# A change to a kernel

A Trainium2 kernel in Tile. Each change is traced through the code before it is run; then its result is given, and at the end why.

## The inputs

From the reference program:

~~~python
D_MODEL = 1024
BATCH = 1
SEQ = 512
DEPTH = 1
CHUNK = 64
EPS = 1e-6
D_A = D_MODEL
CONV_A = 3
D_B = D_MODEL
LRU_HEADS = 16
LRU_BW = D_B // LRU_HEADS
CONV_B = 4
LRU_C = 8.0
D_C = D_MODEL
RWKV_HEAD = 64
RWKV_HEADS = D_C // RWKV_HEAD
R_W = 64
R_A = 64
R_V = 32
R_G = 128
LNX_EPS = RWKV_HEAD * 1e-5
D_FF = 4 * D_MODEL
N_BRANCH = 3
COLS_A = 3 * D_A
COLS_B = 2 * D_B
COLS_GATE = N_BRANCH * D_MODEL
COLS_C = 3 * D_C + R_W + R_A + R_G
N_IN = COLS_A + COLS_B + COLS_GATE + COLS_C
kernel_name = "hybrid_conv_rglru_rwkv7_block"
_drawn_inputs = setup_inputs
def setup_inputs(seed: int = 0) -> dict:
    key = jax.random.key(seed)
    ks = iter(jax.random.split(key, 48))
    L = DEPTH
    def nrm(shape, scale):
        return jax.random.normal(next(ks), shape, jnp.float32) * scale
    def uni(shape, lo, hi):
        return jax.random.uniform(next(ks), shape, jnp.float32, lo, hi)
    rad = uni((L, D_B), 0.9, 0.999)
    lru_a_param = jnp.log(jnp.expm1(-jnp.log(rad)))
    LV = max(L - 1, 0)
    return {
        "x": nrm((BATCH, SEQ, D_MODEL), 1.0),
        "norm1_g": 1.0 + nrm((L, D_MODEL), 0.05),
        "w_in": nrm((L, D_MODEL, N_IN), D_MODEL ** -0.5),
        "merge_b": nrm((L, COLS_GATE), 0.01),
        "conv_a_w": nrm((L, CONV_A, D_A), CONV_A ** -0.5),
        "lru_conv_w": nrm((L, CONV_B, D_B), CONV_B ** -0.5),
        "lru_conv_b": nrm((L, D_B), 0.01),
        "lru_wa": nrm((L, LRU_HEADS, LRU_BW, LRU_BW), LRU_BW ** -0.5),
        "lru_ba": nrm((L, D_B), 0.01),
        "lru_wi": nrm((L, LRU_HEADS, LRU_BW, LRU_BW), LRU_BW ** -0.5),
        "lru_bi": nrm((L, D_B), 0.01),
        "lru_a_param": lru_a_param,
        "rwkv_mu": uni((L, COLS_C), 0.0, 1.0),
        "rwkv_w0": uni((L, D_C), -6.0, 1.0),
        "rwkv_w2": nrm((L, R_W, D_C), 0.1 * R_W ** -0.5),
        "rwkv_a0": nrm((L, D_C), 0.1),
        "rwkv_a2": nrm((L, R_A, D_C), 0.1 * R_A ** -0.5),
        "rwkv_g2": nrm((L, R_G, D_C), R_G ** -0.5),
        "rwkv_kk": 0.85 + nrm((L, D_C), 0.05),
        "rwkv_ka": 1.0 + nrm((L, D_C), 0.05),
        "rwkv_rk": nrm((L, RWKV_HEADS, RWKV_HEAD), 0.1),
        "rwkv_lnx_g": 1.0 + nrm((L, D_C), 0.05),
        "rwkv_lnx_b": nrm((L, D_C), 0.01),
        "rwkv_v0": 1.0 + nrm((LV, D_C), 0.1),
        "rwkv_v1": nrm((LV, D_MODEL, R_V), D_MODEL ** -0.5),
        "rwkv_v2": nrm((LV, R_V, D_C), 0.1 * R_V ** -0.5),
        "w_out": nrm((L, D_MODEL, D_MODEL), D_MODEL ** -0.5),
        "norm2_g": 1.0 + nrm((L, D_MODEL), 0.05),
        "mlp_w1": nrm((L, D_MODEL, D_FF), D_MODEL ** -0.5),
        "mlp_w2": nrm((L, D_FF, D_MODEL), D_FF ** -0.5),
        "final_g": 1.0 + nrm((D_MODEL,), 0.05),
    }
def setup_inputs(seed=0):
    import zlib
    import numpy as np
    out = dict(_drawn_inputs(seed))
    spreads = {}
    factors = {'merge_b': 8.0,
     'lru_conv_b': 8.0,
     'lru_ba': 173.692,
     'lru_bi': 64.0,
     'rwkv_w2': 8.0,
     'rwkv_a0': 5.036,
     'rwkv_a2': 5.255,
     'rwkv_kk': 4.772,
     'rwkv_ka': 4.207,
     'rwkv_lnx_g': 4.028,
     'rwkv_lnx_b': 29.548}
    for name, (base, spread) in spreads.items():
        noise = np.random.default_rng([zlib.crc32(name.encode()), seed]).standard_normal(out[name].shape)
        drawn = base * np.exp(spread * noise) if base else spread * noise
        out[name] = __import__('jax').numpy.asarray(drawn.astype(out[name].dtype))
    for name, factor in factors.items():
        out[name] = (out[name] * factor).astype(out[name].dtype)
    return out
~~~

## The kernel

This version passes the check below. Parts that the changes do not touch are left out, as marked.

~~~python
from contextlib import ExitStack
import numpy as np
import concourse.bass as bass
import concourse.tile as tile
from concourse import mybir
from concourse._compat import with_exitstack
F32 = mybir.dt.float32
F32R = mybir.dt.float32r
I32 = mybir.dt.int32
AF = mybir.ActivationFunctionType
ALU = mybir.AluOpType
AX = mybir.AxisListType.X
PSUM = bass.MemoryType.PSUM
DRAM = bass.MemoryType.DRAM
P = 128
OFF, OFFS, OFFP = 160, 20, 30
CP, CPV, CPI, CPC, CPN = 150, 20, 0, 20, 5
HOT = 6000
N_LA, N_TT, NINV, NG_T, N_LOAD = 8, 1, 24, 4, 6
N_KRV = 22
FILL = {1: (4, 13, 5), 2: (36, 13, 5), 3: (4, 13, 5)}
R0, R1, R2, R3 = 0.85, 0.8, 0.85, 1.6
NWARM = 2
NL, AHEAD = 3, 4
NPAIR, NPS = 16, 8
S = 512
AL, ALM = 256, 2048
D = 1024
KT = 8
NG = 4
NC = 8
L = 64
FF = 4096
NF = FF // P
EPS = 1e-6
LNX_EPS = 64e-5
CW = 0.6065306597126334
GELU_C = 1.5957691216057308
RSQ = 1597463007.0
PAR_N = ["mu_k", "mu_r", "kk", "ka", "rk", "w0", "a0"]
PAR_Q = ["ba", "bi", "mga", "mgb", "mgc", "mu_v", "ca0", "ca1", "ca2", "lc0", "lc1", "lc2", "lc3",
         "lcb", "ap", "lg", "lb"]
PAR = PAR_N + PAR_Q + ["n1", "n2"]
PI = {n: i for i, n in enumerate(PAR)}
HEADS = tuple((x, h) for x in range(8) for h in (1, 0))
def perm_q(q):
    g, h = q // 2, q % 2
    return np.concatenate([np.arange(64) + 64 * (4 * g + 2 * jj + h) for jj in range(2)])
PERM = np.concatenate([perm_q(q) for q in range(8)])
C_B, C_C, C_X, C_XB, C_GB, C_GA = 0, 1024, 2048, 3072, 4096, 5120
C_R, C_K, C_V, C_LR = 8192, 9216, 10240, 11264
def chunk_plan():
    cols, names = [], {}
    def add(name, c):
        names[name] = len(cols)
        cols.append(c)
    nat = lambda base, j: base + np.arange(128) + 128 * j
    per = lambda base, q: base + perm_q(q)
    add(("lr", 0), C_LR + np.arange(128))
    add(("lr", 1), C_LR + 128 + np.arange(128))
    for g in range(NG):
        for jj in range(2):
            add(("k", 2 * g + jj), nat(C_K, 2 * g + jj))
            add(("r", 2 * g + jj), nat(C_R, 2 * g + jj))
        for h in range(2):
            add(("v", 2 * g + h), per(C_V, 2 * g + h))
    for q in range(8):
        for nm, base in (("c", C_C), ("x", C_X), ("b", C_B), ("ga", C_GA), ("xb", C_XB),
                         ("gb", C_GB), ("gatb", C_GA + 1024), ("gc", C_GA + 2048)):
            add((nm, q), per(base, q))
    return cols, names
COLS, CN = chunk_plan()
@with_exitstack
def block_kernel(ctx, tc, xt, win, par, mulr, sw, wout, w1, w2, fg, cst, eyes, out):
    nc = tc.nc
    v, ac, gp, pe, sy = nc.vector, nc.scalar, nc.gpsimd, nc.tensor, nc.sync
    def tt(o, a, b, op):
        return v.tensor_tensor(out=o, in0=a, in1=b, op=op)
    def stt(o, a, s, b, op0, op1):
        return v.scalar_tensor_tensor(out=o, in0=a, scalar=s, in1=b, op0=op0, op1=op1)
    def ts2(o, a, s1, s2, op0, op1):
        return v.tensor_scalar(out=o, in0=a, scalar1=s1, scalar2=s2, op0=op0, op1=op1)
    MUL, ADD, SUB, MAX = ALU.mult, ALU.add, ALU.subtract, ALU.max
    def f(t):
        return t.bitcast(F32)
    cp = ctx.enter_context(tc.tile_pool(name="cp", bufs=1))
    wp = ctx.enter_context(tc.tile_pool(name="wp", bufs=2))
    dp = ctx.enter_context(tc.tile_pool(name="dp", bufs=1, space=DRAM))
    ident = cp.tile([P, P], F32, name="ident")
    bd = cp.tile([P, P], F32R, name="bd")
    mask = cp.tile([P, P], F32, name="mask")
    part = cp.tile([P, len(PAR), KT], F32, name="part")
    mul = cp.tile([P, 2], F32, name="mul")
    epst = cp.tile([P, 1], F32, name="epst")
    x2d = dp.tile([4, P, D], F32, name="x2d")
    pv = lambda n, j: part[:, PI[n], j:j + 1]
    def load_w(src):
        with tc.high_priority(offset=OFF):
            w = new_w()
            sy.dma_start(w[0], src)
            split_w(w, slice(0, D))
            return w
    def new_w():
        return (wp.tile([P, D], F32, tag="raw", name="raw", bufs=2),
                wp.tile([P, D], F32R, tag="whi", name="whi", bufs=3, align_bytes=AL),
                wp.tile([P, D], F32R, tag="wlo", name="wlo", bufs=3, align_bytes=AL))
    def split_w(w, sl):
        raw, hi, lo = w
        ac.copy(hi[:, sl], raw[:, sl])
        tt(lo[:, sl], raw[:, sl], f(hi[:, sl]), SUB)
    def load_half(w, src, i):
        sl = slice(i * S, (i + 1) * S)
        sy.dma_start(w[0][:, sl], src[:, sl])
        split_w(w, sl)
    def wslice(w, kt):
        sl = slice(kt * P, (kt + 1) * P)
        return w[1][:, sl], w[2][:, sl]
    def split(pool, src, tag, rows=slice(0, P), bufs=None):
        th, tl = tag if type(tag) is tuple else (tag + "h", tag + "l")
        hi = pool.tile([P, S], F32R, tag=th, name=th, bufs=bufs)
        lo = pool.tile([P, S], F32R, tag=tl, name=tl, bufs=bufs)
        ac.copy(hi[rows], src)
        tt(lo[rows], src, f(hi[rows]), SUB)
        return hi, lo
    def mm3(ps, wh, wl, xh, xl, start=True, stop=True):
        pe.matmul(ps, wh, xh, start=start, stop=False)
        pe.matmul(ps, wh, xl, start=False, stop=False)
        pe.matmul(ps, wl, xh, start=False, stop=stop)
    def pin(n, mm):
        if not n:
            mm()
            return
        with tc.high_priority(offset=HOT):
            m = mm()
        if m is not None:
            tc.keep_in_program_order(m)
    def rsqrt(x, y, t):
        ts2(y.bitcast(I32), x.bitcast(I32), -0.5, RSQ, MUL, ADD)
        for _ in range(3):
            tt(t, x, y, MUL)
            stt(t, t, -0.5, y, MUL, MUL)
            stt(y, t, 1.5, y, ADD, MUL)
    def rsqrt_rows(pool, o, ps, low, scale=1.0):
        w = pool.tile([P, S], F32, tag="rqw", name="rqw")
        q = pool.tile([P, 3, 16], F32, tag="rqq", name="rqq")
        v.transpose(w, ps)
        wv = w.rearrange("p (b j) -> p b j", j=32)[:, :, 0]
        if scale == 1.0:
            v.tensor_scalar(out=q[:, 0], in0=wv, scalar1=low, scalar2=None, op0=MAX)
        else:
            ts2(q[:, 0], wv, scale, low, MUL, ADD)
        rsqrt(q[:, 0], q[:, 1], q[:, 2])
        v.transpose(o, q[:, 1].unsqueeze(2).to_broadcast([P, 16, 32]))
    ht_ctx = ExitStack()
    htp = ht_ctx.enter_context(tc.tile_pool(name="htp", bufs=1, side="right"))
    hh = htp.tile([P, KT, S], F32R, name="hh", align_bytes=AL)
    hl = htp.tile([P, KT, S], F32R, name="hl", align_bytes=AL)
    ps = ExitStack()
    pp = ps.enter_context(tc.tile_pool(name="pp", bufs=3, space=PSUM))
    pm = ps.enter_context(tc.tile_pool(name="pm", bufs=2, space=PSUM))
    pc = ps.enter_context(tc.tile_pool(name="pc", bufs=1, space=PSUM))
    pro_ctx = ExitStack()
    pro = pro_ctx.enter_context(tc.tile_pool(name="pro", bufs=1, side="right"))
    gr_ctx = ExitStack()
    sp = gr_ctx.enter_context(tc.tile_pool(name="sp", bufs=1))
    HT = S // 2
    def bv_tile(q, dt=F32):
        return sp.tile([P, S], dt, tag=f"bv{q}", name="bv" if dt == F32 else "ml", align_bytes=AL)
    BV = [None] * KT
    lgh, lgl = (sp.tile([P, S], F32R, name=n) for n in ("lgh", "lgl"))
    dv = sp.tile([P, 7, KT], F32, name="dv")
    PL = sp.tile([P, NG, 2, NC], F32, name="PL")
    p1_ctx = ExitStack()
    p1 = p1_ctx.enter_context(tc.tile_pool(name="p1", bufs=1))
    xT = p1.tile([P, KT, S], F32, tag="AXt", name="xT")
    xgh_ = [p1.tile([P, 4, S], F32R, tag=t, name="xgh") for t in ("BKT", "Z")]
    xgh = lambda kt: xgh_[kt // 4][:, kt % 4]
    xgl = pro.tile([P, KT, S], F32R, name="xgl", align_bytes=AL)
    rsb = pro.tile([P, S], F32, name="rsb")
    ones = pro.tile([P, P], F32, name="ones")
    zer = p1.tile([P, S], F32, tag="dg", name="zer")
    gp.memset(zer, 0.0)
    gp.memset(ones, 1.0)
    n1t = pro.tile([P, KT], F32, name="n1t")
# ... lines 185 to 196 left out
    one = cp.tile([P, 1], F32, name="one")
    gp.memset(one, 1.0)
    wu = pc.tile([P, S], F32, tag="pu", name="wu")
    for i in range(NWARM):
        pe.matmul(wu, ones, zer, start=True, stop=True)
    pst = pm.tile([P, S], F32, tag="pm", name="pst")
    warm = pro.tile([P, 1], F32, name="warm")
    ac.activation(warm, epst[:, 0:1], AF.Tanh)
    t_lr0 = pp.tile([P, S], F32, tag="pp", name="pp")
    sqp_ctx = ExitStack()
    sqp = sqp_ctx.enter_context(tc.tile_pool(name="sqp", bufs=1))
    for kt in range(KT):
        sq = (p1 if kt % 2 else sqp).tile([P, S], F32, tag=f"v{kt // 2 % 2}" if kt % 2 else f"sq{kt // 2}", name="sq")
        ac.activation(xgh(kt), xT[:, kt], AF.Copy, scale=n1t[:, kt:kt + 1])
        stt(xgl[:, kt], xT[:, kt], n1t[:, kt:kt + 1], f(xgh(kt)), MUL, SUB)
        with tc.high_priority(offset=OFFP):
            ac.activation(sq, xT[:, kt], AF.Square)
# ... lines 214 to 218 left out
    with tc.high_priority(offset=OFFP):
        rsqrt_rows(pro, rsb, pst, EPS, 1.0 / D)
    c0 = pro.tile([P, P], F32, name="c0")
# ... lines 222 to 226 left out
    def pro_scale():
        for kt in range(KT):
            tt(xT[:, kt], xT[:, kt], rsb, MUL)
            ac.activation(hh[:, kt], xT[:, kt], AF.Copy, scale=n1t[:, kt:kt + 1])
            stt(hl[:, kt], xT[:, kt], n1t[:, kt:kt + 1], f(hh[:, kt]), MUL, SUB)
        ac.copy(bd, c0)
    def proj_raw(w, t):
        for kt in range(KT):
            mm3(t, *wslice(w, kt), xgh(kt), xgl[:, kt], start=kt == 0, stop=kt == KT - 1)
    mpd = dp.tile([KT, P, S], F32, name="mpd")
    axd = dp.tile([NC, P, NG, 2, 4, L], F32, name="axd")
    bkd = dp.tile([NC, P, NG, 2, P], F32, name="bkd")
    rtd = dp.tile([NC, P, NG, 2, L], F32, name="rtd")
    ttd = dp.tile([L, NG, NC * 4, L], F32, name="ttd")
    vtd = dp.tile([NC, L, NG, 4, L], F32, name="vtd")
    lad = [dp.tile([P, 32, 32], F32, name=f"lad{p_}") for p_ in range(2)]
    odd = [dp.tile([L, 32, 32], F32, name=f"odd{p_}") for p_ in range(2)]
    smk = p1.tile([P, S], F32, name="smk")
    gp.memset(smk, 1.0)
    gp.memset(smk.rearrange("p (c t) -> p c t", c=NC)[:, :, 0:1], 0.0)
    def proj(name):
        w = load_w(win[CN[name]])
        t = pp.tile([P, S], F32, tag="pp", name="pp")
        for kt in range(KT):
            wh, wl = wslice(w, kt)
            mm3(t, wh, wl, hh[:, kt], hl[:, kt], start=kt == 0, stop=kt == KT - 1)
            if kt % 2 == 1 and kt < KT - 1:
                yield
        return t
    def drain(gen):
        for _ in gen:
            pass
    def shift(pt, mu, omu, o):
        ac.activation(o, pt, AF.Copy, scale=omu)
        stt(o[:, 1:], pt[:, 0:S - 1], mu, o[:, 1:], MUL, ADD)
    sqp_ctx.close()
    pk_ctx = ExitStack()
    pk = pk_ctx.enter_context(tc.tile_pool(name="pk", bufs=1))
    def W(tag, bufs=1):
        return wk.tile([P, S], F32, tag=tag, name=tag, bufs=bufs)
    def WP(tag, bufs=1):
        return pk.tile([P, S], F32, tag=tag, name=tag, bufs=bufs)
    def unscaled(t, tag):
        o = pro.tile([P, S], F32, tag=tag, name=tag)
        tt(o, t, rsb, MUL)
        return o
    t_lr1 = pp.tile([P, S], F32, tag="pp", name="pp")
    proj_raw(wlr[1], t_lr1)
    omul = p1.tile([P, 2], F32, name="omul")
    for i, (n, c) in enumerate((("mu_k", -1.0), ("mu_r", -1.0), ("ka", -0.5), ("mu_v", -1.0))):
        ts2(dv[:, i], part[:, PI[n]], c, 1.0, MUL, ADD)
    half = part[:, PI["w0"]:PI["mgc"] + 1]
    v.tensor_scalar(out=half, in0=half, scalar1=0.5, scalar2=None, op0=MUL)
    v.tensor_scalar(out=part[:, PI["ka"]], in0=part[:, PI["ka"]], scalar1=0.5, scalar2=None, op0=MUL)
# ... lines 281 to 286 left out
    t_k0 = pp.tile([P, S], F32, tag="pp", name="pp")
    proj_raw(load_w(win[CN[("k", 0)]]), t_k0)
    t_r0 = pc.tile([P, S], F32, tag="pS", name="r0")
    proj_raw(load_w(win[CN[("r", 0)]]), t_r0)
    ac.activation(lr[0:64], lr[0:64], AF.Tanh)
    lws = p1.tile([P, S], F32R, name="lws")
    las = p1.tile([P, S], F32R, name="las")
    ac.copy(lws[0:64], lr[0:64])
    tt(lws[64:128], lr[0:64], f(lws[0:64]), SUB)
    ac.copy(las[64:128], lr[64:128])
    tt(las[0:64], lr[64:128], f(las[64:128]), SUB)
    with tc.high_priority(offset=OFFS):
        pro_scale()
    lg = WP("rs")
    shift(unscaled(t_lr1, "us1"), mul[:, 1:2], omul[:, 1:2], lg)
    ac.activation(lg, lg, AF.Tanh, scale=0.5)
    ts2(lg, lg, 0.5, 0.5, MUL, ADD)
    ac.copy(lgh, lg)
    tt(lgl, lg, f(lgh), SUB)
    k0 = WP("ks")
    shift(unscaled(t_k0, "us0"), pv("mu_k", 0), dvp(OMK, 0), k0)
# ... lines 308 to 311 left out
    t0, t1, t2 = (p1.tile([P, KT], F32, name=f"spt{i}") for i in range(3))
# ... lines 313 to 327 left out
    def load_sw(pool, tag, j, a, n):
        raw = wp.tile([P, 2, P], F32, tag="swr", name="swr", bufs=2)
        sy.dma_start(raw[:, 0:n], sw[j, :, a:a + n])
        hi = pool.tile([P, n, P], F32R, tag=tag + "h", name=tag + "h", bufs=1)
        lo = pool.tile([P, n, P], F32R, tag=tag + "l", name=tag + "l", bufs=1)
        ac.copy(hi, raw[:, 0:n])
        m = tt(lo, raw[:, 0:n], f(hi), SUB)
        if tag == "swc":
            tc.keep_in_program_order(m)
        return hi, lo
    def c3(t):
        return t.rearrange("p (c t) -> p c t", c=NC)
    class G:
        pass
    def krv(g, G_):
        G_.AR = pk.tile([P, 2, NC, 2, L], F32, tag="AR", name="AR")
        G_.BK = pk.tile([P, 2, NC, 2, L], F32, tag="BK", name="BK")
        vs = [p1.tile([P, S], F32, tag=f"v{h}", name=f"v{h}") for h in range(2)]
        for jj in range(2):
# ... lines 347 to 361 left out
            pw = pm.tile([P, S], F32, tag="pm", name="pw")
            pe.matmul(pw, swh[:, 0], lws, start=True, stop=False)
            pe.matmul(pw, swl[:, 0], lws, start=False, stop=True)
            sig = WP("a1")
            ac.activation(sig, pw, AF.Tanh, bias=pv("w0", j), scale=0.5)
            ac.activation(sig, sig, AF.Identity, bias=one[:, 0:1])
            pa = pm.tile([P, S], F32, tag="pm", name="pa")
# ... lines 369 to 373 left out
            pn = pm.tile([P, S], F32, tag="pm", name="pn")
# ... lines 375 to 378 left out
            stt(kk, ks, pv("kk", j), kk, MUL, MUL)
            cum = WP("a2")
            v.tensor_tensor_scan(out=cum, data0=smk, data1=sig, initial=0.0, op0=MUL, op1=ADD)
            PP = pk.tile([P, NC, L + 1], F32, tag="PPt", name="PPt")
# ... lines 383 to 385 left out
            v.tensor_copy(PL[:, g, jj], PP[:, :, L])
            pinv = WP("a3")
            ac.activation(pinv, cum, AF.Exp, scale=0.5 * CW)
            stt(G_.AR[:, jj, :, 0], c3(kk), -1.0, PP[:, :, 0:L], MUL, MUL)
# ... lines 390 to 392 left out
            stt(G_.BK[:, jj, :, 0], c3(t_), 0.5, c3(pinv), MUL, MUL)
            kp = WP("a2")
            ac.activation(kp, av, AF.Identity, scale=pv("ka", j), bias=dvp(OKA, j))
            tt(kp, kp, ks, MUL)
# ... lines 397 to 399 left out
            for h in range(2):
                r = slice(64 * h, 64 * h + 64)
                stt(rk[h][64 * jj:64 * jj + 64], rs[r], part[r, PI["rk"], j:j + 1], kp[r], MUL, MUL)
        for jj in range(2):
# ... lines 404 to 406 left out
            gp.dma_start(rtd[:, :, g, jj].rearrange("c p t -> p c t"), G_.AR[:, jj, :, 1])
        rk = [split(pk, rk[h], ("a1", "a3") if h else "b") for h in range(2)]
        for h in range(2):
            q = 2 * g + h
# ... lines 411 to 413 left out
        for h in range(2):
            pb = pm.tile([P, S], F32, tag="pm", name="pb")
# ... lines 416 to 420 left out
        for b in range(2):
            pt = pm.tile([P, 2, 2, P], F32, tag="pm", name="pV")
# ... lines 423 to 425 left out
            vt = p1.tile([P, 2, 2, P], F32, tag="vt", name="vt", bufs=2)
            ac.copy(vt, pt)
            for i in range(2):
                c = 2 * (2 * b + i)
# ... lines 430 to 432 left out
    def four_banks(name):
        return [pc.tile([P, 4, P], F32, tag=t, name=name) for t in ("pu", "pS", "py")] + \
            [pm.tile([P, 4, P], F32, tag="pm", name=name)]
    def amat(g, G_):
        G_.AX = p1.tile([P, 2, NC, 4, L], F32, tag="AXt", name="AXt")
        for c4 in range(2):
            pts = four_banks("pA")
            for i in range(16):
                ci, jj, h = i // 4, 1 - i // 2 % 2, i % 2
                c = 4 * c4 + ci
                rows = slice(64 * h, 64 * h + 64)
                pin(True, lambda: pe.matmul(pts[2 * h + jj][:, ci], G_.BK[rows, jj, c], G_.AR[rows, jj, c],
                                 start=True, stop=True))
# ... lines 446 to 461 left out
        BKT = p1.tile([P, NC, 2, P], F32, tag="BKT", name="BKT")
        for c2, pt in enumerate(four_banks("pB")):
            for i in range(4):
                c, jj = 2 * c2 + i // 2, i % 2
                pin(c2 + i, lambda: pe.transpose(pt[:, i], G_.BK[:, jj, c].rearrange("p a t -> p (a t)"), ident))
            ac.copy(BKT[:, 2 * c2:2 * c2 + 2].rearrange("p c j t -> p (c j) t"), pt)
        gp.dma_start(bkd[:, :, g].rearrange("c p j x -> p c (j x)"), BKT.rearrange("p c j x -> p c (j x)"))
        yield
    def inverse(pr):
        Z = p1.tile([P, 2, 32, 32], F32, tag="Z", name="Z")
        la, xt = Z[:, 0], Z[:, 1]
        dg = p1.tile([P, 32, 32], F32, tag="dg", name="dg")
# ... lines 474 to 476 left out
        for _ in range(N_LA):
# ... lines 478 to 487 left out
        for _ in range(N_TT):
# ... lines 489 to 492 left out
        for _ in range(N_TT):
# ... lines 494 to 496 left out
        for gi in range(2):
            for b in range(2):
                r, t = 64 * b + 32 * gi, slice(32 * b, 32 * b + 32)
                gp.dma_start(ttd[t, 2 * pr + gi, :, t], TT[r:r + 32])
        for _ in range(NINV):
            yield CPI
        for half in range(2):
            pg = pm.tile([P, 16, 32], F32, tag="pm", name="pG")
            for n in range(32):
                i, gi = n // 2, n % 2
                l, r, o = 16 * half + i, slice(32 * gi, 32 * gi + 32), slice(64 + 32 * gi, 96 + 32 * gi)
                pin(n, lambda: pe.matmul(pg[o, i], od[r, l], d1[r, l], start=True, stop=True))
            ac.copy(gs[64:128, 16 * half:16 * half + 16], pg[64:128])
            yield
        for _ in range(NG_T):
            yield 0
        for half in range(2):
            pg = pm.tile([P, 16, 32], F32, tag="pm", name="pT")
            for n in range(32):
                i, gi = n // 2, n % 2
                l, r, o = 16 * half + i, slice(32 * gi, 32 * gi + 32), slice(64 + 32 * gi, 96 + 32 * gi)
                pin(n + half, lambda: pe.matmul(pg[r, i], gs[o, l], TT[o, l], start=True, stop=True))
            ac.copy(od[:, 16 * half:16 * half + 16], pg[0:64])
            yield
        for gi in range(2):
            gp.dma_start(ttd[0:32, 2 * pr + gi, :, 32:64], od[32 * gi:32 * gi + 32])
    C = {"St": None, "c": 0}
    def load_chunk(c):
        ax = C["ph2"].tile([P, NG, 2, 4, L], F32, tag="ax", name="ax", bufs=2)
        sv = C["ph2"].tile([P, NG, 4, L], F32, tag="sv", name="sv", bufs=2)
        tc_ = C["ph2"].tile([L, NG, 4, L], F32, tag="tc", name="tc", bufs=2)
        rt = C["ph2"].tile([P, 8, L], F32, tag="rt", name="rt", bufs=2)
        bk = C["ph2"].tile([P, 8, P], F32, tag="bk", name="bk", bufs=2)
# ... lines 530 to 540 left out
    def by_tile(t):
        return t.rearrange("p (g j) v -> p g j v", j=2)
    def chain():
        nxt = load_chunk(0)
        for _ in range(N_LOAD):
            yield CPC
        for c in range(NC):
# ... lines 548 to 551 left out
            pu = pc.tile([P, 8, L], F32, tag="pu", name="pu")
            rows = slice(64, 128) if St is None else slice(0, 128)
            if St is not None:
                v.tensor_copy(sv[0:64, :, 0:2], by_tile(St[0:64]))
                ac.copy(sv[0:64, :, 2:4], by_tile(St[64:128]))
            for n, (x, h) in enumerate(HEADS):
                g, e = x // 2, 2 * h + x % 2
                pin(n, lambda: pe.matmul(pu[64 * h:64 * h + 64, x], ax[rows, g, 0, e], sv[rows, g, e],
                                 start=True, stop=True))
            u0 = C["ph2"].tile([L, NG, 4, L], F32, tag="u0", name="u0")
            v.tensor_copy(u0[:, :, 0:2], by_tile(pu[0:64]))
            ac.copy(u0[:, :, 2:4], by_tile(pu[64:128]))
            py = pc.tile([P, 8, L], F32, tag="py", name="py")
            def out_mm(x, h, w, y, first, last, behind):
                pin(behind, lambda: pe.matmul(py[64 * h:64 * h + 64, x], w, y, start=first and x == 0, stop=last,
                                              skip_group_check=True))
            if St is not None:
                for x, h in HEADS:
                    r = slice(64 * h, 64 * h + 64)
                    out_mm(x, h, rt[r, x], St[r, x], True, False, True)
            yield CPC
# ... lines 573 to 575 left out
            v.tensor_copy(sv[0:64, :, 0:2], by_tile(pu[0:64]))
            ac.copy(sv[0:64, :, 2:4], by_tile(pu[64:128]))
            yield CPC
            Sn = None
            if c < NC - 1:
                pS = pc.tile([P, 8, L], F32, tag="pS", name="pS")
# ... lines 582 to 585 left out
                Sn = C["ph2"].tile([P, 8, L], F32, tag="St", name="St", bufs=2)
# ... lines 587 to 589 left out
                else:
                    tm = C["ph2"].tile([P, 8, L], F32, tag="Stm", name="Stm")
                    tt(tm, pS, St, ADD)
                    tt(Sn, tm, pl, MUL)
            for n, (x, h) in enumerate(HEADS):
                g, e = x // 2, 2 * h + x % 2
                out_mm(x, h, ax[:, g, 1, e], sv[:, g, e], St is None, True, n or c < NC - 1)
            ac.copy(C["Y"][:, c], py)
            C["St"] = Sn
            if c % 2 == 1:
# ... lines 600 to 603 left out
    def norm(c_lo, c_hi):
        n = 8 * (c_hi - c_lo)
        Y = C["Y"][:, c_lo:c_hi].rearrange("p c x v -> p (c x) v")
        st = C["ph2"].tile([P, 3, 16], F32, tag="gst", name="gst")
# ... lines 608 to 610 left out
        sq = C["ph2"].tile([P, 16, L], F32, tag="ysq", name="ysq")[:, 0:n]
# ... lines 612 to 616 left out
    def fin_m(g):
        ys = [C["ph2"].tile([P, S], F32, tag="ym", name="ym", bufs=2) for _ in range(2)]
        for th in range(2):
            pt = pm.tile([P, 4, P], F32, tag="pm", name="pYt")
            for i in range(4):
                pe.transpose(pt[:, i], C["Y"][:, 4 * th + i, 2 * g:2 * g + 2].rearrange("p j v -> p (j v)"), ident)
            for h in range(2):
                tl = slice(HT * th, HT * th + HT)
                tt(ys[h][:, tl].rearrange("p (c t) -> p c t", t=L), pt[:, :, 64 * h:64 * h + 64],
                   GQ[2 * g + h][:, tl].rearrange("p (c t) -> p c t", t=L), MUL)
        for h in range(2):
            q, y = 2 * g + h, ys[h]
            tt(y, y, BV[q], ADD)
            GQ[q], BV[q] = gq_tile(q, F32R), bv_tile(q, F32R)
            ac.copy(GQ[q], y)
            tt(BV[q], y, f(GQ[q]), SUB)
        yield
    def gate(q):
        yc = wk.tile([P, S], F32, tag="g3", name="yc")
        gp.dma_start(yc, mpd[q])
        gt = wk.tile([P, S], F32, tag="gc", name="gc")
        t = yield from proj(("gc", q))
        ac.activation(gt, t, AF.Tanh, bias=pv("mgc", q), scale=0.5)
        swh, swl = load_sw(wk, "swc", q, 4, 1)
        pg = pm.tile([P, S], F32, tag="pm", name="pg2")
# ... lines 642 to 644 left out
        ac.activation(GQ[q], gt, AF.Copy, scale=dvp(HLG, q))
# ... lines 646 to 648 left out
    def ab(q):
        px = W("u2")
        t = yield from proj(("xb", q))
        ac.copy(px, t)
        u = W("u1")
        ac.activation(u, px, AF.Identity, scale=pv("lc3", q), bias=pv("lcb", q))
# ... lines 655 to 659 left out
        t = yield from proj(("gb", q))
        ac.copy(gb, t)
        yield
        gt = W("u5")
        t = yield from proj(("gatb", q))
        ac.activation(gt, t, AF.Tanh, bias=pv("mgb", q), scale=0.5)
# ... lines 666 to 668 left out
        t = yield from proj(("c", q))
        ac.copy(cs, t)
        yield
        swh, swl = load_sw(wk, "swb", q, 2, 2)
        pga = pm.tile([P, S], F32, tag="pm", name="pga")
        mm3(pga, swh[:, 0], swl[:, 0], uh, ul)
        ga = W("u2")
        ac.activation(ga, pga, AF.Tanh, bias=pv("ba", q), scale=0.5)
        pgi = pm.tile([P, S], F32, tag="pm", name="pgi")
        mm3(pgi, swh[:, 1], swl[:, 1], uh, ul)
        gi = W("u3")
        ac.activation(gi, pgi, AF.Tanh, bias=pv("bi", q), scale=0.5)
        stt(u, gi, 1.0, u, ADD, MUL)
        a = W("u4")
        ac.activation(a, ga, AF.Exp, scale=dvp(N4, q), bias=dvp(N4, q))
        ac.activation(ga, ga, AF.Tanh, scale=dvp(P4, q), bias=dvp(P4, q))
        g2 = W("u3")
        ac.activation(g2, gb, AF.Square)
        ac.activation(g2, g2, AF.Copy, scale=0.044715, bias=1.0)
        tt(g2, g2, gb, MUL)
        ac.activation(g2, g2, AF.Tanh, scale=0.5 * GELU_C)
        stt(gb, g2, 1.0, gt, ADD, MUL)
        a2 = W("u5")
        ac.activation(a2, a, AF.Square)
        stt(ga, a2, 1.0, ga, ADD, MUL)
        ac.activation(ga, ga, AF.Sqrt)
        v.memset(ga[:, 0:1], 1.0)
# ... lines 696 to 701 left out
        t = yield from proj(("x", q))
        ac.copy(xs, t)
        tt(cs, xs, cs, MUL)
        y = W("g3")
        ac.activation(y, cs, AF.Copy, scale=pv("ca2", q))
# ... lines 707 to 710 left out
        t = yield from proj(("b", q))
        ac.copy(bs, t)
        tt(y, bs, y, MUL)
        yield
        gt = W("g1")
        t = yield from proj(("ga", q))
        ac.activation(gt, t, AF.Tanh, bias=pv("mga", q), scale=0.5)
# ... lines 718 to 721 left out
    def chainit(*gens):
        for x_ in gens:
            yield from x_
    def weave(crit, fill, r, base=CP):
        acc, cp = 0.0, base
        while True:
            with tc.high_priority(offset=cp):
                c = next(crit, weave)
            if c is weave:
                break
            cp = base if c is None else c
            acc += r
            while acc >= 1.0:
                acc -= 1.0
                next(fill, None)
    M = {}
    wk_ctx = ExitStack()
    wk = wk_ctx.enter_context(tc.tile_pool(name="wk", bufs=1, side="right"))
    GS = [G() for _ in range(NG)]
# ... lines 741 to 743 left out
        for _ in range(lead):
# ... lines 745 to 747 left out
        for _ in krv(g, GS[g]):
# ... lines 749 to 754 left out
        for _ in range(gap):
# ... lines 756 to 771 left out
    C["ph2"] = ph2_ctx.enter_context(tc.tile_pool(name="ph2", bufs=1))
    GQ = [None] * KT
    def gq_tile(q, dt=F32):
        return C["ph2"].tile([P, S], dt, tag=f"gq{q}", name="gq" if dt == F32 else "mh", align_bytes=AL)
    C["Y"] = C["ph2"].tile([P, NC, 8, L], F32, name="Y")
    ss2 = cp.tile([P, 2, 4], F32, name="ss2")
    h2_ctx, xr_ctx = ExitStack(), ExitStack()
    def fill_chain():
# ... lines 780 to 788 left out
        h2p = h2_ctx.enter_context(tc.tile_pool(name="h2p", bufs=1, side="right"))
        M["h2h"] = h2p.tile([P, KT, S], F32R, name="h2h", align_bytes=ALM)
        M["h2l"] = h2p.tile([P, KT, S], F32R, name="h2l", align_bytes=ALM)
        xrp = xr_ctx.enter_context(tc.tile_pool(name="xrp", bufs=1, side="right"))
        M["xrp"] = xrp
        x2T = M["x2T"] = xrp.tile([P, KT, S], F32, name="x2T")
# ... lines 795 to 802 left out
    def w_out_end(mo, acc):
        x2 = M["x2T"][:, mo]
        tt(x2, acc, x2, ADD)
        hi = M["h2h"][:, mo]
        ac.activation(hi, x2, AF.Copy, scale=pv("n2", mo))
        stt(M["h2l"][:, mo], x2, pv("n2", mo), f(hi), MUL, SUB)
    def w_out():
        for mo in range(KT):
            w = load_w(wout[mo])
            acc = pp.tile([P, S], F32, tag="pp", name="acc")
            for q in range(KT):
                mm3(acc, *wslice(w, q), GQ[q], BV[q], start=q == 0, stop=q == KT - 1)
            w_out_end(mo, acc)
    def to_tokens(th):
        for i in (2 * th, 2 * th + 1):
            for half in range(2):
                tp = pm.tile([P, S], F32, tag="pm", name="tp")
# ... lines 820 to 822 left out
                st = M["xrp"].tile([P, S], F32, tag="st", name="st", bufs=2)
                v.tensor_copy(st, tp)
                gp.dma_start(x2d[i, :, half * S:(half + 1) * S], st)
                sj = M["xrp"].tile([P, S], F32, tag="sj", name="sj")
                ac.activation(sj, tp, AF.Square, accum_out=ss2[:, half, i:i + 1])
                yield
    def token_roots(o):
        q = cp.tile([P, 3, 4], F32, name="rsq")
# ... lines 831 to 833 left out
        ones_r = cp.tile([P, P], F32R, name="ones_r")
        ac.copy(ones_r, one.to_broadcast([P, P]))
        dg = M["xrp"].tile([P, 4, P], F32, tag="sj", name="dgr")
        tt(dg, ident.unsqueeze(1).to_broadcast([P, 4, P]), q[:, 1].unsqueeze(2).to_broadcast([P, 4, P]), MUL)
        hi, lo = (M["xrp"].tile([P, S], F32R, tag="st", name=n, bufs=2) for n in ("dgh", "dgl"))
        dg = dg.rearrange("p i t -> p (i t)")
        ac.copy(hi, dg)
        tt(lo, dg, f(hi), SUB)
        for _ in range(5):
            yield
        pr = pm.tile([P, S], F32, tag="pm", name="rt")
        pe.matmul(pr, ones_r, hi, start=True, stop=False)
        pe.matmul(pr, ones_r, lo, start=False, stop=True)
        ac.copy(o, pr)
    fc = fill_chain()
    weave(chain(), fc, R3)
# ... lines 850 to 854 left out
    NP_ = NPAIR
    HS = S // 2
    with tc.tile_pool(name="mw", bufs=2) as mw, \
            tc.tile_pool(name="apool", bufs=1) as apool, \
            ExitStack() as apool2:
        def half_tiles(p):
            one_ = [apool.tile([P, 2, HS], F32R if p < NPS else F32, tag="ATh", name="ATh", bufs=NP_ + 1,
                               align_bytes=AL)]
            if p < NPS:
                one_.append(apool.tile([P, 2, HS], F32R, tag="ATl", name="ATl", bufs=NPS, align_bytes=AL))
            two_ = ap2.tile([P, 3, HS], F32, name=f"at2_{p}")
            three_ = ap2.tile([P, 2, HS], F32, name=f"at3_{p}")
            return one_, two_, three_
        def mlp1(t, w, beside=None, keep=False):
            for kt in range(KT):
                wh, wl = wslice(w, kt)
                mm3(t, wh, wl, h2h[:, kt], h2l[:, kt], start=kt == 0, stop=kt == KT - 1)
                if beside and (kt) % 2 == 1:
                    next(beside, None)
            if beside and not keep:
                drain(beside)
        AT, ONE = [None] * NP_, [None] * NP_
        rsb = mw.tile([P, S], F32, tag="rsb", name="rsb2", bufs=1)
        def relu2_row(fi, t):
            r = mw.tile([P, S], F32, tag="r", name="r")
            stt(r, t, 0.0, rsb, MAX, MUL)
            p, odd_ = fi // 2, fi % 2
            if not odd_:
                AT[p] = half_tiles(p)
            t1_, t2_, t3_ = AT[p]
            a12, s2, a22, s3, s4 = t2_[:, 0], t2_[:, 1], t2_[:, 2], t3_[:, 0], t3_[:, 1]
            rv = (r[:, 0:HS], r[:, HS:S])
            if not odd_:
                ONE[p] = mw.tile([P, 2, HS], F32, tag="one", name="one", bufs=1) if p < NPS else t1_[0]
                ac.activation(ONE[p][:, 0], rv[0], AF.Square)
                ac.activation(s3, rv[1], AF.Square)
            else:
                rr = r.rearrange("p (h t) -> p h t", h=2)
                ac.activation(t2_[:, 0:3:2], rr, AF.Square)
                a11, s1 = ONE[p][:, 0], ONE[p][:, 1]
                tt(s1, s3, a22, SUB)
                tt(s2, s1, a11, SUB)
                tt(s4, a12, s2, ADD)
                tt(s3, a11, s3, SUB)
                if p < NPS:
                    ac.copy(t1_[0], ONE[p])
                    tt(t1_[1], ONE[p], f(t1_[0]), SUB)
        wait_ = []
        for fi in range(NF):
            t = pc.tile([P, S], F32, tag=("pu", "pS", "py")[fi], name="p1") if fi < 3 else \
                pp.tile([P, S], F32, tag="pp", name="p1")
            w = load_w(w1[fi])
            if fi == 2:
                roots = token_roots(rsb)
            mlp1(t, w, to_tokens(fi) if fi < 2 else roots if fi < 4 else None, fi == 2)
            if fi == 3:
                xr_ctx.close()
                ap2 = apool2.enter_context(tc.tile_pool(name="ap2", bufs=1))
            wait_.append((fi, t))
            if fi >= 3:
                for x_ in wait_:
                    relu2_row(*x_)
                wait_.clear()
        ac.activation(epst, epst, AF.Sqrt)
        gp.memset(epst, EPS)
        h2_ctx.close()
        with tc.tile_pool(name="fin", bufs=1, side="right") as fin:
            xr = fin.tile([P, 4, D], F32, name="xr2")
            bank = lambda pool, tag: pool.tile([P, S], F32, tag=tag, name="acc")
            BX = [bank(pp, "pp"), bank(pp, "pp")]
            BZ = [bank(pp, "pp"), bank(pm, "pm")]
            BY = [bank(pm, "pm"), bank(pc, "pu")]
            BW = [bank(pc, "pS"), bank(pc, "py")]
            begun = set()
            H0, H1 = slice(0, S), slice(S, D)
            def prod(b, xs, ws, last=False, tiles=(0, 1)):
                xh, xl = xs
                wh, wl = ws
                for i in tiles:
                    ms = slice(i * P, (i + 1) * P)
                    for n, (x_, w_) in enumerate(((xh, wh), (xl, wh), (xh, wl))):
                        pe.matmul(b[i], x_[:, ms], w_, start=id(b[i]) not in begun, stop=last and n == 2,
                                  skip_group_check=True)
                        begun.add(id(b[i]))
            def fold(b, i, tok, hs):
                if b is BX and hs is H1:
                    tt(xr[:, tok, hs], xr[:, tok, hs], b[i], SUB)
                else:
                    tt(xr[:, tok, hs], b[i], xr[:, tok, hs], ADD)
            def spare(shape, name, dt=F32R):
                return apool.tile(shape, dt, tag="ATl", name=name, bufs=NPS, align_bytes=AL)
            def parts(raw, tag, n):
                hi, lo = (spare([P, n, HS], tag + t) if n == 2 else
                          fin.tile([P, n, HS], F32R, tag=tag + t, name=tag + t, bufs=2, align_bytes=AL)
                          for t in "hl")
                ac.copy(hi, raw)
                tt(lo, raw, f(hi), SUB)
                return [(hi[:, k], lo[:, k]) for k in range(n)]
            def two(w):
                return (w[1][:, H0], w[2][:, H0]), (w[1][:, H1], w[2][:, H1])
            nraw = [0]
            def new_w2():
                nraw[0] += 1
                raw = fin.tile([P, D], F32, tag="raw", name="raw") if nraw[0] % 3 == 0 else \
                    wp.tile([P, D], F32, tag="raw", name="raw", bufs=2)
                return (raw,) + tuple(wp.tile([P, D], F32R, tag=t, name=t, bufs=3, align_bytes=AL)
                                      for t in ("whi", "wlo"))
            TT_ = [None] * NP_
            ev = lambda p: 2 * p
            od_ = lambda p: 2 * p + 1
            def prep1(p):
                with tc.high_priority(offset=OFF):
                    w = new_w2()
                    sy.dma_start(w[0], w2[ev(p)])
                    TT_[p] = mw.tile([P, S], F32, tag="r", name="T") if p < 2 else \
                        mw.tile([P, S], F32, tag="one", name="T", bufs=1) if p == 2 else \
                        apool.tile([P, S], F32, tag="ATh", name="T", bufs=NP_ + 1, align_bytes=AL)
                    tt(TT_[p], w[0][:, H1], w[0][:, H0], ADD)
                    ac.copy(w[1][:, H0], w[0][:, H0])
                    tt(w[2][:, H0], w[0][:, H0], f(w[1][:, H0]), SUB)
                    ac.copy(w[1][:, H1], TT_[p])
                    tt(w[2][:, H1], TT_[p], f(w[1][:, H1]), SUB)
                    if p >= NPS:
                        return w, parts(AT[p][0][0], "a2", 2)
                    h_, l_ = AT[p][0]
                    return w, [(h_[:, k], l_[:, k]) for k in range(2)]
            def prep2(p):
                with tc.high_priority(offset=OFF):
                    w = new_w2()
                    sy.dma_start(w[0][:, H0], w2[od_(p)][:, H0])
                    T = TT_[p]
                    tt(w[0][:, H1], w[0][:, H0], T, ADD)
                    split_w(w, slice(0, D))
                    th, tl = spare([P, S], "th"), spare([P, S], "tl")
                    ac.copy(th, T)
                    tt(tl, T, f(th), SUB)
                    return w, (th, tl), parts(AT[p][1], "a3", 3)
            def prep3(p):
                with tc.high_priority(offset=OFF):
                    w = new_w2()
                    sy.dma_start(w[0][:, H0], w2[od_(p)][:, H1])
                    sy.dma_start(w[0][:, H1], w2[ev(p)][:, H1])
                    tt(w[0][:, H1], w[0][:, H0], w[0][:, H1], ADD)
                    split_w(w, slice(0, D))
                    return w, parts(AT[p][2], "a2", 2)
            def sum2(p, after):
                if p < NP_:
                    x_ = f(after[:, 0:1])
                    m = gp.tensor_tensor(out=fin.tile([P, 1], F32, tag="gate", name="gate", bufs=2), in0=x_, in1=x_,
                                         op=MUL)
                    tc.keep_in_program_order(m)
                    m = gp.dma_start(TT_[p], w2[od_(p)][:, H1], accum_op=ADD)
                    tc.keep_in_program_order(m)
            sums = fin.tile([P, 4, 2], F32, name="fss")
            x0f = [None] * 4
            def first(i, o):
                x0f[i] = o
                junk = mw.tile([P, S], F32, tag="one", name="fj", bufs=1)
                ac.activation(junk, xr[:, i, H0], AF.Square, accum_out=sums[:, i, 0:1])
                gp.tensor_tensor(out=o, in0=xr[:, i, H0], in1=fgt[0], op=MUL)
            def second(i, b):
                ss, x1, o = sums[:, i], xr[:, i, H1], x0f[i]
                sd = fin.tile([P, 2], F32, tag="fsd", name="fsd", bufs=2)
                if b is not None:
                    tt(x1, b, x1, ADD)
                junk = mw.tile([P, S], F32, tag="one", name="fj", bufs=1)
                ac.activation(junk, x1, AF.Square, accum_out=ss[:, 1:2])
                tt(sd[:, 0:1], ss[:, 0:1], ss[:, 1:2], ADD)
                ac.activation(sd[:, 1:2], sd[:, 0:1], AF.Sqrt, bias=epst[:, 0:1], scale=1.0 / D)
                v.reciprocal(sd[:, 0:1], sd[:, 1:2])
                stt(x1, x1, sd[:, 0:1], fgt[1], MUL, MUL)
                sy.dma_start(out[i, :, S:D], x1)
                ac.activation(o, o, AF.Copy, scale=sd[:, 0:1])
                (ac if i == 1 else sy).dma_start(out[i, :, 0:S], o)
            for p in range(NP_):
                w, a_ = prep1(p)
                w0, w1_ = two(w)
                if p % 2 == 0 and p // 2 < 4:
                    sy.dma_start(xr[:, p // 2], x2d[p // 2])
                prod(BX, a_[0], w0, p == NP_ - 1)
                prod(BZ, a_[1], w1_, p == NP_ - 1)
                if p >= NP_ - AHEAD:
                    sum2(p - NP_ + AHEAD, w[1])
            with tc.high_priority(offset=OFF):
                for i in range(2):
                    fold(BX, i, i, H0)
                    fold(BZ, i, 2 + i, H1)
            for p in range(NP_):
                w, t_, a_ = prep2(p)
                sum2(p + AHEAD, w[1])
                w0, w1_ = two(w)
                prod(BY, a_[0], w0, p == NP_ - 1)
                prod(BW, a_[2], w1_, p == NP_ - 1)
                prod(BX, a_[1], t_, p == NP_ - 1)
            with tc.high_priority(offset=OFF):
                for i in range(2):
                    fold(BX, i, i, H1)
                    fold(BY, i, i, H0)
                    fold(BW, i, 2 + i, H0)
            fgt = [fin.tile([P, S], F32, tag="a3h", name="fgt", bufs=2, align_bytes=AL) for _ in range(2)]
            late = []
            for p in range(NP_):
                if p == NP_ // 2:
                    for t, hs in zip(fgt, (H0, H1)):
                        sy.dma_start(t, fg[:, hs].to_broadcast([P, S]))
                if p == NP_ // 2 + 2:
                    for i in range(2):
                        first(i, mw.tile([P, S], F32, tag="r", name="x0f"))
                    ac.activation(fin.tile([P, 1], F32, name="rt0"), sums[:, 1, 0:1], AF.Sqrt)
                w, a_ = prep3(p)
                w0, w1_ = two(w)
                if p < NP_ - NL:
                    prod(BZ, a_[1], w0)
                else:
                    late.append((a_[1], w0))
                prod(BX, a_[0], w1_, p == NP_ - 1)
            with tc.high_priority(offset=OFF):
                for i in range(2):
                    for hs in (H0, H1):
                        fold(BX, i, 2 + i, hs)
            for i in range(2):
                first(2 + i, spare([P, S], "x0f", F32))
            for i in range(2):
                second(2 + i, None)
            for i in range(2):
                for n, (xs, ws) in enumerate(late):
                    prod(BZ, xs, ws, n == NL - 1, (i,))
                with tc.high_priority(offset=OFF):
                    second(i, BZ[i])
        ps.close()
def pack(inp):
    g = {k: np.ascontiguousarray(np.asarray(a)) for k, a in inp.items()}
    z = {}
    z["xt"] = g["x"].reshape(S, D).T.reshape(KT, P, S)
    win = g["w_in"][0]
    cols = np.concatenate(COLS)
    z["win"] = win[:, cols].reshape(KT, P, len(COLS), P).transpose(2, 1, 0, 3).reshape(len(COLS), P, 1024)
    nat = lambda a: a.reshape(KT, P).T
    per = lambda a: a[PERM].reshape(KT, P).T
    mu = g["rwkv_mu"][0]
    vecs = {"mu_k": mu[1024:2048], "mu_r": mu[0:1024], "kk": g["rwkv_kk"][0], "ka": g["rwkv_ka"][0],
            "w0": g["rwkv_w0"][0], "a0": g["rwkv_a0"][0], "rk": g["rwkv_rk"][0].reshape(-1),
            "mu_v": mu[2048:3072], "ap": g["lru_a_param"][0], "lcb": g["lru_conv_b"][0],
            "ba": g["lru_ba"][0], "bi": g["lru_bi"][0], "lg": g["rwkv_lnx_g"][0],
            "lb": g["rwkv_lnx_b"][0], "mga": g["merge_b"][0][0:1024],
            "mgb": g["merge_b"][0][1024:2048], "mgc": g["merge_b"][0][2048:3072],
            "n1": g["norm1_g"][0], "n2": g["norm2_g"][0]}
    for i in range(3):
        vecs[f"ca{i}"] = g["conv_a_w"][0, i]
    for i in range(4):
        vecs[f"lc{i}"] = g["lru_conv_w"][0, i]
    z["par"] = np.stack([(per if n in PAR_Q else nat)(vecs[n]) for n in PAR], axis=1)
    z["mulr"] = mu[3072:3328].reshape(2, P).T
    sw = np.zeros((8, P, 5, P), np.float32)
    g2 = g["rwkv_g2"][0][:, PERM]
    for j in range(8):
        js = slice(j * P, (j + 1) * P)
        sw[j, 0:64, 0] = g["rwkv_w2"][0][:, js]
        sw[j, 64:128, 0] = g["rwkv_w2"][0][:, js]
# ... lines 1114 to 1116 left out
        for jj in range(2):
            hd = PERM[j * P + 64 * jj] // 64
            r = slice(64 * jj, 64 * jj + 64)
            sw[j, r, 2, r] = g["lru_wa"][0, hd]
            sw[j, r, 3, r] = g["lru_wi"][0, hd]
# ... lines 1122 to 1133 left out
    z["eyes"] = np.tile(np.eye(32, dtype=np.float32).reshape(1, 1024), (P, 1))
    return {k: np.ascontiguousarray(a, dtype=a.dtype) for k, a in z.items()}
_NAMES = ["xt", "win", "par", "mulr", "sw", "wout", "w1", "w2", "fg", "cst", "eyes"]
def kernel(**inputs):
# ... lines 1138 to 1142 left out
    for n in _NAMES:
        a = z[n]
        arrays[f"in_{n}"] = a
        args.append(nc.dram_tensor(f"in_{n}", a.shape, mybir.dt.from_np(a.dtype), kind="ExternalInput").ap())
    o = nc.dram_tensor("out_0", (4, P, D), F32, kind="ExternalOutput").ap()
# ... lines 1148 to 1152 left out
~~~

## The check

Each version is built for the chip and then run in the instruction-level simulator with its race detector on. The run must end, and the outputs must be finite and agree with the reference within bounds. A version can fail by a data race, a semaphore race, a deadlock, NaN or inf, wrong values, a read of memory that it has not written, or a refusal by the build. The simulator fills memory that was never written with NaN and refuses most reads of bytes that still belong to an earlier tile. Tile gives a tile its slot at its first write; tiles of one tag take their slots in the order in which the code first writes them, while other ready work may be reordered; a deadlock over slots is found when the kernel is built. The race detector takes semaphore waits and drains, with what follows from them, as order. Queue order serves between TensorE's matmuls and transposes, except in the row-tile case below; on another engine it does not order a compute instruction's write after an earlier compute instruction's read, whatever the distance. It also counts as data races, when nothing orders them, two engines on one PSUM bank and 32-partition quadrant, reads included; two matmuls from different row tiles of one tiling mode into one bank and quadrant; and two Pool instructions in which different Q7 cores both read or both write the same 16 partitions, the cores being counted from each operand's start partition. A wait on an engine's compute instruction covers its earlier compute instructions. Most reads of SBUF or PSUM bytes last written under another tensor's name are refused, padding included.

## Change 1, to the kernel above

~~~diff
--- before.py
+++ after.py
@@ -21,7 +21,7 @@
 FILL = {1: (4, 13, 5), 2: (36, 13, 5), 3: (4, 13, 5)}
 R0, R1, R2, R3 = 0.85, 0.8, 0.85, 1.6
 NWARM = 2
-NL, AHEAD = 3, 4
+NL, AHEAD = 4, 4
 NPAIR, NPS = 16, 8
 S = 512
 AL, ALM = 256, 2048
@@ -926,7 +926,7 @@
             BY = [bank(pm, "pm"), bank(pc, "pu")]
             BW = [bank(pc, "pS"), bank(pc, "py")]
             begun = set()
-            H0, H1 = slice(0, S), slice(S, D)
+            H0, H1, H2 = slice(0, S), slice(S, D), slice(0, HS)
             def prod(b, xs, ws, last=False, tiles=(0, 1)):
                 xh, xl = xs
                 wh, wl = ws
@@ -995,8 +995,19 @@
                     sy.dma_start(w[0][:, H0], w2[od_(p)][:, H1])
                     sy.dma_start(w[0][:, H1], w2[ev(p)][:, H1])
                     tt(w[0][:, H1], w[0][:, H0], w[0][:, H1], ADD)
-                    split_w(w, slice(0, D))
-                    return w, parts(AT[p][2], "a2", 2)
+                    if p < NP_ - NL:
+                        split_w(w, slice(0, D))
+                        return two(w), parts(AT[p][2], "a2", 2)
+                    held = [apool.tile([P, S], F32R, tag="ATh", name="late", bufs=NP_ + 1, align_bytes=AL)
+                            for _ in range(4)]
+                    for raw, h_, l_ in ((w[0][:, H0], held[0], held[1]), (AT[p][2][:, 1], held[2][:, H2], held[3][:, H2])):
+                        ac.copy(h_, raw)
+                        tt(l_, raw, f(h_), SUB)
+                    split_w(w, H1)
+                    hs = [fin.tile([P, HS], F32R, tag="a3" + t, name="s3" + t, bufs=2, align_bytes=AL) for t in "hl"]
+                    ac.copy(hs[0], AT[p][2][:, 0])
+                    tt(hs[1], AT[p][2][:, 0], f(hs[0]), SUB)
+                    return ((held[0], held[1]), two(w)[1]), [hs, (held[2][:, H2], held[3][:, H2])]
             def sum2(p, after):
                 if p < NP_:
                     x_ = f(after[:, 0:1])
@@ -1061,8 +1072,7 @@
                     for i in range(2):
                         first(i, mw.tile([P, S], F32, tag="r", name="x0f"))
                     ac.activation(fin.tile([P, 1], F32, name="rt0"), sums[:, 1, 0:1], AF.Sqrt)
-                w, a_ = prep3(p)
-                w0, w1_ = two(w)
+                (w0, w1_), a_ = prep3(p)
                 if p < NP_ - NL:
                     prod(BZ, a_[1], w0)
                 else:
~~~

### Trace

1. The diff, hunk by hunk.
- `NL, AHEAD = 4, 4`: `NL` goes from 3 to 4. It is used in pass three of the MLP (`p < NP_ - NL`) and in `n == NL - 1`.
- `H2 = slice(0, HS)`: a new name for columns 0 to 255.
- `prep3`: for p < 12 it returns `two(w)` and the old "a2" parts. For p = 12 to 15 it takes four [P, 512] F32R tiles of tag `ATh` (pool `apool`, `bufs=NP_ + 1` = 17). It also takes two [P, 256] F32R tiles of tags `a3h` and `a3l` (pool `fin`, bufs 2), and splits only `H1` of `w`.
- The pass-three loop unpacks `(w0, w1_), a_ = prep3(p)`. No PSUM bank changes, and there are no hand-written semaphores.

2. The `NL` count. With `NP_` = 16, p = 0 to 11 call `prod(BZ, a_[1], w0)` at once and p = 12 to 15 append to `late`, which holds four entries. The final loop runs n = 0 to 3 and stops with `n == NL - 1` = 3, the last entry. Question: is a partial sum dropped or stopped early? Each p reaches `BZ` exactly once per bank `i`, and only n = 3 passes `last`, so the count closes.

3. Values of the late branch. Formerly `w0` was the split of `w[0][:, H0]` and `a_[1]` the split of `AT[p][2][:, 1]`. Now `held[0]`, `held[1]` hold high and low of `w[0][:, H0]`, while `held[2][:, H2]`, `held[3][:, H2]` hold high and low of `AT[p][2][:, 1]`, which is [P, 256] like the slice. The return `((held[0], held[1]), two(w)[1]), [hs, (...)]` gives `w0`, `w1_`, `a_[0] = hs` from `AT[p][2][:, 0]`, and `a_[1]`. `prod` slices `x_[:, ms]` with ms 0:128 and 128:256, inside 256 columns. The algebra is unchanged.

4. Unwritten bytes. For p = 12 to 15, `w[1][:, H0]` and `w[2][:, H0]` are never written. Question: does anything read them? `two(w)[0]` is built but discarded, and `two(w)[1]` covers only `H1`, which `split_w(w, H1)` writes. Columns 256 to 511 of `held[2]`, `held[3]` are also unwritten, and only `H2` is returned. `w[0]` is filled by two DMAs before its readers. No stray read.

5. Operands. `ac.copy` is ScalarE on SBUF, `tt` is VectorE on SBUF, and the matmuls take F32R operands from SBUF, as the other parts do. All start at partition 0, so VectorE's two SBUF inputs share a quadrant. The Trainium skill's VectorE page warns about inputs in different quadrants, and that does not arise here.

6. Slots of `ATh`. Sixteen `AT[p][0][0]` tiles take 16 of 17. In pass one `TT_[p]` for p = 3 to 15 uses the tag: p = 3 takes the spare slot, p = 4 the slot of `AT[0]` after its `prod`, and so on, 13 tiles in all. Those are read last in `prep2(p)` (`tt(w[0][:, H1], w[0][:, H0], T, ADD)`, `ac.copy(th, T)`, `tt(tl, ...)`), with the accumulate DMA of `sum2` before that. By pass three all 17 come free in turn. The late tiles need 4 × 4 = 16, held until the last `prod(BZ, xs, ws, ...)`. Nothing later takes `ATh`. 16 ≤ 17, so this tag closes.

7. Slots of `whi`/`wlo` (bufs 3). The old version held three `w` in `late`. Now the late `w` is needed only for `w1_` in `prod(BX, a_[0], w1_, ...)` of its own trip, so slots turn over. `raw` is read in its own `prep3`. These close.

8. Slots of `ATl` (8). For p < 12 two "a2" tiles per trip are read within the trip's `prod` pair. The late trips no longer use the tag, and the two `x0f` spares after the loop fit. This closes.

9. Slots of `a3h` and `a3l` (`fin`, bufs 2 each). Writers of `a3h` in code order: `parts(AT[p][1], "a3", 3)` in pass two, 16 tiles, each freed after its `prod` calls. Then `fgt = [fin.tile([P, S], F32, tag="a3h", name="fgt", bufs=2, ...) for _ in range(2)]`, first written at p = 8 by `sy.dma_start(t, fg[:, hs].to_broadcast([P, S]))`. Then the new `hs[0]`, because `tag="a3" + t` with t = "h" is `a3h` in the same pool. Its first write is `ac.copy(hs[0], AT[p][2][:, 0])` at p = 12. Question: is an `a3h` slot free at p = 12?

10. Lifetimes at p = 12. The pass-two tiles of p = 14 and 15 finish, and `fgt[0]`, `fgt[1]` take both slots at p = 8. Readers of `fgt[0]`: `first(i, ...)` at p = 10 for tokens 0 and 1, and `first(2 + i, spare(...))` after the loop. Readers of `fgt[1]`: `stt(x1, x1, sd[:, 0:1], fgt[1], MUL, MUL)` in all four `second` calls, after the loop. So neither slot is released before the code that follows p = 15. `hs[0]` of p = 12 would be the third live tile on two slots.

11. Question: can the later readers run early and free a slot? `first(2, ...)` reads `xr[:, 2, H0]`, which is written by `fold(BX, i, 2 + i, hs)`. That fold reads `BX` after the accumulation of pass three, including `prod(BX, a_[0], w1_, p == NP_ - 1)` for p = 12 to 15. At p = 12 `a_[0]` is `hs`, so that matmul waits for `ac.copy(hs[0], ...)`, which waits for an `a3h` slot. The slot of `fgt[0]` waits for `first(3, ...)`, which waits for the fold of `BX`: a closed cycle.

12. The other slot. `fgt[1]` is released after the last `second`, the one that takes `BZ[1]` after the late products. That call follows everything in step 11: `second(3, None)` reads `xr` columns folded from `BX`, and the same tile serves it. This edge also leads back to `hs[0]`.

13. Can a raised priority or order reverse help? `prep3` runs at `offset=OFF`, so its instructions could be ready before the `fgt` DMAs. Tiles of one tag are first written in code order, so `fgt` at p = 8 takes its slots before `hs[0]` at p = 12. Nothing printed lets `hs[0]` pass. If it could, the p = 12 tile would only take its turn early, but that order is excluded.

14. Tag `a3l`: only pass-two parts use it besides `hs[1]`, so two slots turn over per trip. It is not part of the fault, which sits in `a3h` alone. For p < 12 the third pass keeps to "a2", which `parts` with n = 2 sends to `ATl`, so the old code never needed `a3h` beside `fgt`.

15. Space: tile `hs` is 1 KiB, below the 3 KiB of [P, 3, 256] that already sizes `a3h` and `a3l`. `late` tiles are 2 KiB, the size of `ATh`. No growth is seen, so a refusal for space has no ground.

16. Weighing. Values, reads, shapes and the `ATh` count hold. The left-out lines do not touch the `fin` pool's `a3h` tag, as all of its code from the final block is printed. The one fault is certain on every schedule: the third live `a3h` tile at p = 12 waits on releases of `fgt` that depend on its own products. The forecast is a slot deadlock found when the kernel is built.

Verdict before the run: it deadlocks (chance of passing: 3 in 100).

### Result

The version deadlocked.

~~~text
DeadlockException: Deadlock detected!
Tile s3h_9245 (needed by I-9247, InstTensorCopy from kernel.py::1008) is waiting for a slot of tag 'a3h' of pool 'fin' (bufs=2); all of that tag's slots are held by fgt_8927, fgt_8928.
Tile whi_9308 (needed by I-9321, InstTensorCopy from kernel.py::109) is waiting for a slot of tag 'whi' (without tag= or offset=, a tile's tag is its name) of pool 'wp' (bufs=3); all of that tag's slots are held by whi_9230, whi_9256, whi_9282.
If the tiles on a line above must be live at the same time, raise bufs= for their tag or give some of them another tag.
  line 1158, in kernel: with tile.TileContext(nc) as tc:
~~~

## Trying a fix

Steps 9 to 11 found this fault: `s3h_9245` is `hs[0]`, and `fgt_8927` and `fgt_8928` hold both `a3h` slots of `fin`. The `whi_9308` line follows from those blocked products. The late pair needs another tag; `ATl`, which the old parts used, has 8 slots.

~~~diff
--- before.py
+++ after.py
@@ -1005,5 +1005,5 @@
                         tt(l_, raw, f(h_), SUB)
                     split_w(w, H1)
-                    hs = [fin.tile([P, HS], F32R, tag="a3" + t, name="s3" + t, bufs=2, align_bytes=AL) for t in "hl"]
+                    hs = [spare([P, HS], "s3" + t) for t in "hl"]
                     ac.copy(hs[0], AT[p][2][:, 0])
                     tt(hs[1], AT[p][2][:, 0], f(hs[0]), SUB)
~~~

The two tiles of each late trip go to `ATl`, as before the change, and are released by that trip's `BX` products. Those no longer wait for `fgt`, so `whi` and `wlo` turn over too. At 1 KiB each they fit the 2 KiB slots, and the two `x0f` tiles still find room. The remaining risk is a fault hidden in the 16 held `ATh` tiles, against 17 slots; that count closes, so a pass is very likely. Chance of passing: 93 in 100.

The patched version passed the check.

The run confirms that moving the late pair to `ATl` ends the deadlock and that the late tiles find slots in `ATh`; it was in the simulator, not on a chip. The patch cures the fault and gives up nothing of the change: `NL` stays 4, and `w[0][:, H0]` and `AT[p][2][:, 1]` still go to held tiles.

## Why change 1 failed

The slots of a tag are shared by all tiles of the same pool that name it, and each is freed once the last access to its tile has finished. Where the last readers of all the tiles that hold its slots depend on a tile that still waits for a slot of the tag, no order that Tile may choose can help, since it keeps the first writes of a tag in code order. Before the change `parts` with n = 2 took its slots from `ATl` for every trip of pass three, so nothing that the products needed had to wait behind `fgt`.

On a chip. The build stops while the instructions are being ordered, so no program exists and nothing reaches a chip.

The trace in hindsight. Steps 9 to 11 decided it, and the message bears them out.

Step 14 is false in "so two slots turn over per trip": pass-two `parts` take one `a3l` tile a trip. Step 7's "so slots turn over" and "These close." are false for the failing version, where `a_[0]` blocks the product on `w1_`; they hold once the late pair gets its slots.

The pass of the patched version settles the count in step 6: the 16 late tiles fit within the 17 slots of `ATh`.

To carry over. When a change puts a new tile on an existing tag, list the tiles that hold that tag's slots at its first write, and check whether their last readers depend on the new tile's result.
